# A change to a kernel

A Trainium2 kernel in raw Bass. Each change is traced through the code before it is run; then its result is given, and at the end why.

## The inputs

From the reference program:

~~~python
D_MODEL = 1024
BATCH = 1
SEQ = 256
DEPTH = 2
CHUNK = 128
A_GROUPS = 4
A_GROUP_DIM = 128
A_WIDTH = A_GROUPS * A_GROUP_DIM
B_HEADS = 4
B_HEAD_DIM = 128
B_WIDTH = B_HEADS * B_HEAD_DIM
B_ROT = B_HEAD_DIM // 4
IDX_HEADS = 4
IDX_DIM = 64
IDX_ROT = IDX_DIM // 4
TOPK_MAX = 256
Q_BLOCK = 128
C_WIDTH = 512
CONV_WIDTH = 3
N_BRANCH = 3
D_IN = 2 * A_WIDTH + 3 * B_WIDTH + IDX_HEADS * IDX_DIM + IDX_DIM + IDX_HEADS + 3 * C_WIDTH + N_BRANCH * D_MODEL
N_GROUPS = 4
EXP_PER_GROUP = 8
N_EXPERTS = N_GROUPS * EXP_PER_GROUP
TOP_K_EXP = 2
D_FF_EXPERT = 512
MOE_BLOCK = 128
ROPE_THETA = 500000.0
EPS = 1e-6
NEG = -1e30
kernel_name = "hybrid_gmlp_dsa_shortconv_hiermoe"
_drawn_inputs = setup_inputs
def setup_inputs(seed: int = 0) -> dict:
    key = jax.random.key(seed)
    ks = jax.random.split(key, 20)
    f32 = jnp.float32
    nrm = lambda k, shape, scale: jax.random.normal(k, shape, f32) * scale
    return {
        "x": nrm(ks[0], (BATCH, SEQ, D_MODEL), 1.0),
        "positions": jnp.broadcast_to(jnp.arange(SEQ, dtype=jnp.int32), (BATCH, SEQ)),
        "norm_mix_g": 1.0 + nrm(ks[1], (DEPTH, D_MODEL), 0.02),
        "norm_ffn_g": 1.0 + nrm(ks[2], (DEPTH, D_MODEL), 0.02),
        "norm_final_g": 1.0 + nrm(ks[3], (D_MODEL,), 0.02),
        "w_in": nrm(ks[4], (DEPTH, D_MODEL, D_IN), D_MODEL ** -0.5),
        "gmlp_ws": nrm(ks[5], (DEPTH, A_GROUPS, CHUNK, CHUNK), CHUNK ** -0.5),
        "gmlp_b": 1.0 + nrm(ks[6], (DEPTH, A_GROUPS, CHUNK), 0.02),
        "conv_w": nrm(ks[7], (DEPTH, CONV_WIDTH, C_WIDTH), CONV_WIDTH ** -0.5),
        "w_proj_a": nrm(ks[8], (DEPTH, A_WIDTH, D_MODEL), A_WIDTH ** -0.5),
        "w_proj_b": nrm(ks[9], (DEPTH, B_WIDTH, D_MODEL), B_WIDTH ** -0.5),
        "w_proj_c": nrm(ks[10], (DEPTH, C_WIDTH, D_MODEL), C_WIDTH ** -0.5),
        "w_out": nrm(ks[11], (DEPTH, D_MODEL, D_MODEL), D_MODEL ** -0.5),
        "router_group_w": nrm(ks[12], (DEPTH, D_MODEL, N_GROUPS), D_MODEL ** -0.5),
        "router_group_b": nrm(ks[13], (DEPTH, N_GROUPS), 0.01),
        "router_expert_w": nrm(ks[14], (DEPTH, D_MODEL, N_EXPERTS), D_MODEL ** -0.5),
        "router_expert_b": nrm(ks[15], (DEPTH, N_EXPERTS), 0.01),
        "expert_w_gate": nrm(ks[16], (DEPTH, N_EXPERTS, D_MODEL, D_FF_EXPERT), D_MODEL ** -0.5),
        "expert_w_up": nrm(ks[17], (DEPTH, N_EXPERTS, D_MODEL, D_FF_EXPERT), D_MODEL ** -0.5),
        "expert_w_down": nrm(ks[18], (DEPTH, N_EXPERTS, D_FF_EXPERT, D_MODEL), D_FF_EXPERT ** -0.5),
    }
def setup_inputs(seed=0):
    import zlib
    import numpy as np
    out = dict(_drawn_inputs(seed))
    spreads = {}
    factors = {'norm_final_g': 3.0, 'gmlp_b': 3.575, 'router_group_b': 6.879, 'router_expert_b': 5.078}
    for name, (base, spread) in spreads.items():
        noise = np.random.default_rng([zlib.crc32(name.encode()), seed]).standard_normal(out[name].shape)
        drawn = base * np.exp(spread * noise) if base else spread * noise
        out[name] = __import__('jax').numpy.asarray(drawn.astype(out[name].dtype))
    for name, factor in factors.items():
        out[name] = (out[name] * factor).astype(out[name].dtype)
    return out
~~~

## The kernel

This version passes the check below. Parts that the changes do not touch are left out, as marked.

~~~python
from contextlib import ExitStack
import numpy as np
import concourse.bass as bass
from concourse import mybir
P = 128
ALU = mybir.AluOpType
ACT = mybir.ActivationFunctionType
AX = mybir.AxisListType
F32 = mybir.dt.float32
F32R = mybir.dt.float32r
I32 = mybir.dt.int32
U32 = mybir.dt.uint32
ROPE_THETA = 500000.0
EPS = 1e-6
NEG = -1e30
# ... lines 16 to 21 left out
def build_trunk(nc, x_in, positions, norm_mix_g, norm_ffn_g, norm_final_g, w_in, gmlp_ws, gmlp_b, conv_w,
                w_proj_a, w_proj_b, w_proj_c, w_out, router_group_w, router_group_b,
                router_expert_w, router_expert_b, expert_w_gate, expert_w_up, expert_w_down, out):
    _, S, D = x_in.shape
    DEPTH, _, D_IN = w_in.shape
    NT = S // P
# ... lines 28 to 35 left out
    NG = router_group_w.shape[2]
    NE = router_expert_w.shape[2]
    EPG = NE // NG
    FF = expert_w_gate.shape[3]
    FC = FF // P
    BLK = 64
    QB = P // BLK
    TURNED = P + 2 * 2 * QB
    MAIN_PAIRS = NE // QB
    OVER_BLOCKS = (2 * S) // BLK
    TAB_BLOCKS = OVER_BLOCKS + QB
    MAX_PAIRS = MAIN_PAIRS + OVER_BLOCKS // QB
    assert (S, D, NT, KC, FC) == (256, 1024, 2, 8, 4) and TOPK % 8 == 0 and TOPK <= P
# ... lines 49 to 51 left out
    N_ROUTE = NG + NE
# ... lines 53 to 66 left out
    G_QI, G_Q, G_K, G_V, G_VA, G_U, G_CX, G_CC, G_CB = range(9)
# ... lines 68 to 78 left out
    RESULT = {step: n for n, step in enumerate(STEPS)}
# ... lines 80 to 92 left out
    STAGES = 6
# ... lines 94 to 104 left out
    MAIN_SLOTS = MAIN_PAIRS * PAIR_SLOTS
    LOADS = [sum(1 for n in range(MAIN_SLOTS) if n % SLOTS == s) for s in range(SLOTS)]
    def pair_slot(i, p):
        return (i * PAIR_SLOTS + p) % SLOTS
    LAST = MAIN_PAIRS - 1
    OVER_SLOTS = [pair_slot(LAST, p) for p in range(PAIR_SLOTS)]
# ... lines 111 to 117 stand in the diff
        def sb(name, shape, dt=F32):
            place[name] = -(-nc.sbuf_base // 32) * 32, shape
            return ctx.enter_context(nc.sbuf_tensor(name, shape, dt))
        def rounded(name):
            offset, shape = place[name]
            return nc.alloc_sbuf_tensor_at(name + "_parts", shape, F32R, offset=offset)
# ... lines 124 to 127 left out
        psA, psB, psC, psD = psum("psA"), psum("psB"), psum("psC"), psum("psD")
# ... lines 129 to 143 left out
        selT = sb("selT", [P, NT, P], F32R)[:, :, :]
# ... lines 145 to 191 left out
        hidT = ybT_plain[:, 0:512].rearrange("p (c n) -> p c n", c=FC)
        hid = ybT_plain[:, 512:1024]
        silu = score_work[:, :]
        y_main, y_final = [part[:, :, :].rearrange("p (a h) s -> p a (h s)", a=2) for part in (branch_high[2], branch_low[0])]
# ... lines 196 to 199 left out
        ident = sb("ident", [P, P])
        before = sb("before", [P, P])
# ... lines 202 to 205 left out
        iota = sb("iota", [P, NE])
# ... lines 207 to 213 left out
        rg_all = sb("rg_all", [P, DEPTH, KC, NG])
        re_all = sb("re_all", [P, DEPTH, KC, NE])
        rgb_all = sb("rgb_all", [P, DEPTH, NG])
# ... lines 217 to 233 left out
        wi = sb("wi", [P, NT, IH])
        top8 = sb("top8", [P, 8])
        mx = sb("mx", [P, NT, HEADS])
        den = sb("den", [P, NT, HEADS])
        rden = sb("rden", [P, NT, HEADS])
# ... lines 239 to 249 stand in the diff
        NBL = NE + TAB_BLOCKS
        routing = ycT[:, :, :].rearrange("p m s -> p (m s)")
        taken = [0]
        def part(n):
            taken[0] += n
            return routing[:, taken[0] - n:taken[0]]
        elog = part(NT * NE).rearrange("p (t g e) -> p t g e", t=NT, g=NG)
        em = part(NT * NE).rearrange("p (t g e) -> p t g e", t=NT, g=NG)
        oh0 = part(NT * NE).rearrange("p (t e) -> p t e", t=NT)
        oh1 = part(NT * NE).rearrange("p (t e) -> p t e", t=NT)
# ... lines 260 to 264 left out
        wt_tab = part(NT * NBL).rearrange("p (t b) -> p t b", t=NT)
# ... lines 266 to 297 left out
        pair_freed = sem("pair_freed")
# ... lines 299 to 318 left out
        hidT_ps = sem("hidT_ps")
        scatter_ps = [sem(f"scatter_ps{n}") for n in range(2)]
# ... lines 321 to 339 left out
        route_exp = sem("route_exp")
        trig_act = sem("trig_act")
        selT_act = sem("selT_act")
        silu_act = sem("silu_act")
        hidT_act = sem("hidT_act")
# ... lines 345 to 371 left out
        route_args = sem("route_args")
# ... lines 373 to 379 left out
        y_dve = sem("y_dve")
        x_added = sem("x_added")
# ... lines 382 to 400 left out
        def sync_program(sp):
            for t in range(NT):
                sp.dma_start(x[:, t, :], x_in[0, t * P:(t + 1) * P, :]).then_inc(x_landed, 16)
            for l in range(DEPTH):
# ... lines 405 to 411 left out
                def load_mix(i):
                    if i >= RAWS:
                        wait_used(sp, l, i - RAWS)
                    elif l:
                        sp.wait_ge(pair_freed, ((l - 1) * MAIN_PAIRS + LAST - 1) * STAGES
# ... lines 417 to 444 left out
                def load_ahead(s):
                    if l:
                        sp.wait_ge(pair_freed, done * STAGES)
                    load_main(s)
                for i in range(MIX_SLOTS):
# ... lines 450 to 452 left out
                    if USES[i] == (G_K, 0) and l:
                        sp.wait_ge(pair_freed, done * STAGES)
                    if USES[i] == (G_CX, 0):
                        sp.dma_start(ws_raw[:, :, :], gmlp_ws.rearrange("l g t s -> l t g s")[
                            l:l + 1].rearrange("l t g s -> t (l g) s")).then_inc(ws_landed, 16)
                        sp.dma_start(bs_all[:, :], gmlp_b.rearrange("l g t -> l (g t)")[
                            l:l + 1].to_broadcast([P, WB])).then_inc(ws_landed, 16)
# ... lines 460 to 486 left out
                for n in range(SLOTS, MAIN_SLOTS):
                    i, p = (n - SLOTS) // PAIR_SLOTS, (n - SLOTS) % PAIR_SLOTS
                    if p % QB == 0:
                        sp.wait_ge(pair_freed, (done + i) * STAGES + p // QB + 1)
# ... lines 491 to 497 left out
                with sp.If(over_next > over):
                    with sp.Fori(0, nc.s_assert_within(over_next - over, 0, OVER_BLOCKS // QB)) as i:
                        experts = [sp.value_load(over_i[0:1, bass.ds(i * QB + j, 1)], min_val=0, max_val=NE - 1)
                                   for j in range(QB)]
                        for p in range(PAIR_SLOTS):
                            if p % QB == 0:
                                sp.wait_ge(pair_freed, (done + LAST + i) * STAGES + p // QB + 1)
                                alone(sp)
                            load_part(p, [l * NE + e for e in experts], OVER_SLOTS[p])
            sp.wait_ge(pair_freed, (end - 1) * STAGES + 1)
            sp.dma_start(gfin, norm_final_g.rearrange("(a d) -> a d", a=1).to_broadcast([P, D])).then_inc(gfin_landed, 16)
# ... lines 509 to 512 left out
        def router_loads(sp):
            with nc.allow_non_contiguous_dma(reason="a few gains"):
# ... lines 515 to 518 left out
                sp.dma_start(rgb_all[:, :, :].rearrange("p l n -> p (l n)"),
                              router_group_b.rearrange("(a l) n -> a (l n)", a=1).to_broadcast([P, DEPTH * NG])).then_inc(router_landed, 16)
                sp.dma_start(reb_all[:, :, :].rearrange("p l n -> p (l n)"),
                              router_expert_b.rearrange("(a l) n -> a (l n)", a=1).to_broadcast([P, DEPTH * NE])).then_inc(router_landed, 16)
        def pool_program(pool):
            gp = nc.gpsimd
            gp.memset(ones[:, :], 1.0).then_inc(ones_set, 1)
            gp.memset(ident[:, :], 0.0).then_inc(zeroed, 1)
# ... lines 527 to 549 left out
        def scalar_program(act):
            sc = nc.scalar
# ... lines 552 to 558 left out
            for l in range(DEPTH):
# ... lines 560 to 566 left out
                def mixing_norm():
                    if l:
                        act.wait_ge(pair_freed, start * STAGES)
# ... lines 570 to 576 left out
                    if l == 0:
                        act.wait_ge(setup_link, TRIG_READY)
                        sc.activation(sin[:, :, :], ang[:, 0], ACT.Sin)
                        sc.activation(cos[:, :, :], ang[:, 1], ACT.Sin).then_inc(trig_act, 1)
                    sqrt_table()
                    act.wait_ge(x_landed, 16 * NT)
                    act.wait_ge(x_added, start * 2 + 1)
                    sc.activation(xn[:, 0:D], x[:, 0, :], ACT.Square, accum_out=ss[:, 0:1]).then_inc(ss_act, 1)
                    root_of(0)
                def router_norm():
                    def turned(bank, c, n, t):
                        sc.activation(hT[:, c:c + n, t * P:(t + 1) * P],
                                      bank[:, 0:n * P].rearrange("p (c s) -> p c s", c=n), ACT.Copy).then_inc(routeT_act, 1)
# ... lines 590 to 594 left out
                    sc.activation(xn[:, 0:D], x[:, 0, :], ACT.Square, accum_out=ss[:, 0:1]).then_inc(ss_act, 1)
# ... lines 596 to 605 left out
                def high(*uses):
                    for i in uses:
# ... lines 608 to 610 left out
                        sc.activation(high_and_low(i)[0], mix_slot(i), ACT.Copy).then_inc(high_act, 1)
                def root_of(n):
                    act.wait_ge(inv_dve, l * 3 + n + 1)
                    sc.activation(rstd[:, :], inv[:, :], ACT.Sqrt).then_inc(root, 1)
                def merged_part(half):
                    act.wait_ge(merged_ps, l * 2 + half + 1)
                    sc.activation(merged_high[:, 4 * half:4 * half + 4, :].rearrange("p (b c) s -> p b (c s)", b=2),
                                  (psC, psD)[half][:, :, :], ACT.Copy).then_inc(merged_act, 1)
# ... lines 619 to 621 left out
                def normed(dst, n, func):
                    ps = result(n)
# ... lines 624 to 628 left out
                ps = result(G_QI)
# ... lines 630 to 637 left out
                sc.activation(kiT[:, :], psC[:, 1, 0:S], ACT.Copy).then_inc(idxT_act, 1)
                high(*unit_slots(3))
                normed(k_tok, G_K, ACT.Copy)
                high(unit_slots(4)[0])
                act.wait_ge(score_ps, l * 2 + 1)
                for r in range(2):
                    ins = sc.activation(p0[:, r::2, :], psD[:, r, 0:S].rearrange("p (a s) -> p a s", a=2), ACT.Relu, scale=IDX_SCALE)
                ins.then_inc(rel_act, 1)
                act.wait_ge(score_ps, l * 2 + 2)
                for r in range(2):
                    ins = sc.activation(rel[:, r::2, :], psC[:, r, :].rearrange("p (a s) -> p a s", a=2), ACT.Relu, scale=IDX_SCALE)
                ins.then_inc(rel_act, 1)
                high(unit_slots(4)[1])
                normed(v_tok, G_V, ACT.Copy)
                high(*unit_slots(5))
                act.wait_ge(qT_ps, l + 1)
                sc.activation(qT.rearrange("p (b h) s -> p b (h s)", b=2), psD[:, :, :], ACT.Copy).then_inc(qT_act, 1)
# ... lines 655 to 657 left out
                sc.activation(kT.rearrange("p (b h) s -> p b (h s)", b=2), psC[:, :, :], ACT.Copy).then_inc(kT_act, 1)
                high(*unit_slots(7))
                act.wait_ge(dve_out, l * len(on_dve) + 1 + on_dve.index(G_U))
                sc.activation(uT[:, :, :], uT[:, :, :], ACT.Gelu_apprx_tanh).then_inc(u_act, 1)
                for b, pr, nk in ((0, p0, P), (1, rel, S)):
                    act.wait_ge(exp_args, l * 2 + b + 1)
                    for h in range(HEADS):
                        ins = sc.activation(pr[:, h, 0:nk], pr[:, h, 0:nk], ACT.Exp, bias=mx[:, b, h:h + 1],
# ... lines 666 to 671 left out
                sc.activation(pT[:, 0, :, :].rearrange("p h q -> p (h q)"), psD[:, 1, :], ACT.Copy)
                sc.activation(pT[:, 1:3, :, :].rearrange("p k h q -> p k (h q)"), psC[:, :, :], ACT.Copy).then_inc(pT_act, 1)
                high(*unit_slots(10))
                act.wait_ge(ybT_ps, l + 1)
                sc.activation(ybT[:, :, :].rearrange("p (b h) s -> p b (h s)", b=2), psD[:, :, :], ACT.Copy).then_inc(ybT_act, 1)
                act.wait_ge(wsT_ps, l + 1)
                sc.activation(wsT[:, :, :].rearrange("p h s -> p (h s)"), psC[:, 0, :], ACT.Copy).then_inc(wsT_act, 1)
                act.wait_ge(dve_out, l * len(on_dve) + 1 + on_dve.index(G_CB))
                sc.activation(branch_high[2][:, :, :], ycT[:, :, :], ACT.Copy).then_inc(branch_act, 1)
# ... lines 681 to 689 left out
                sc.activation(ya_high, uT[:, :, :], ACT.Copy).then_inc(branch_act, 1)
# ... lines 691 to 695 left out
                    high(*unit_slots(16 + i))
                merged_part(0)
                high(*unit_slots(19))
                merged_part(1)
                router_norm()
                act.wait_ge(route_args, l + 1)
                sc.activation(ex[:, :, :], ex[:, :, :], ACT.Exp).then_inc(route_exp, 1)
                def y_rounded(g, n, to):
                    sc.activation(to[:, 0, :], psC[:, n, :], ACT.Copy).then_inc(y_act, 1)
                def pair(g, first=False):
                    if not first:
                        act.wait_ge(scatter_ps[0], g)
                        y_rounded(g - 1, 1, y_main)
                    act.wait_ge(selT_ps, g + 1)
                    for j in range(QB):
                        o = slice(j * BLK, (j + 1) * BLK)
                        own = psD[o, 1, P + j:P + j + NT * (TURNED + 2 * QB)].rearrange("p (t n) -> p t n", t=NT)[:, :, 0:2 * QB:QB]
                        sc.activation(w_sum[o, :].rearrange("p (t h) -> p t h", t=NT), own, ACT.Copy, accum_out=slot_w[o, :])
                    sc.activation(selT, psD[:, 1, 0:NT * TURNED].rearrange("p (t n) -> p t n", t=NT)[:, :, 0:P],
# ... lines 715 to 722 stand in the diff
                    y_rounded(g, 0, y_main)
                for i in range(MAIN_PAIRS - 1):
                    pair(start + i, i == 0)
                act.wait_ge(pairs_known, l + 2)
                alone(act)
                over_next = act.value_load(pairs_i[0:1, bass.ds(l + 1, 1)], min_val=0, max_val=(l + 1) * OVER_BLOCKS // QB)
                end = over_next + (l + 1) * MAIN_PAIRS
                with act.Fori(0, nc.s_assert_within(over_next - over + 1, 1, MAX_PAIRS - LAST)) as i:
                    pair(start + LAST + i)
                y_rounded(end - 1, 1, y_final)
            sqrt_table()
            act.wait_ge(x_added, end * 2 + 1)
            sc.activation(xn[:, 0:D], x[:, 0, :], ACT.Square, accum_out=ss[:, 0:1]).then_inc(ss_act, 1)
            act.wait_ge(inv_dve, 3 * DEPTH + 1)
            sc.activation(rstd[:, :], inv[:, :], ACT.Sqrt).then_inc(root, 1)
        def vector_program(dve):
            v = nc.vector
# ... lines 740 to 746 left out
            v.memset(total[:, :], 0.0).then_inc(x_added, 1)
# ... lines 748 to 750 left out
            v.tensor_copy(ident_w[:, 0:P], ident[:, :])
            dve.wait_ge(cols_ps, 1)
            v.tensor_copy(cols[:, :], psD[:, 1, 0:cols.shape[1]]).then_inc(setup_done, 1)
            dve.wait_ge(setup_done, 1)
            def angles():
# ... lines 756 to 760 left out
                setup(v.tensor_scalar(ang[:, 1], ang[:, 2], 1.0 / TWO_PI, ROUND_MAGIC, ALU.mult, ALU.add))
                setup(v.tensor_scalar(ang[:, 1], ang[:, 1], ROUND_MAGIC, None, ALU.subtract))
                setup(v.scalar_tensor_tensor(ang[:, 2], ang[:, 1], -TWO_PI_HI, ang[:, 2], ALU.mult, ALU.add))
                setup(v.scalar_tensor_tensor(ang[:, 2], ang[:, 1], -TWO_PI_MID, ang[:, 2], ALU.mult, ALU.add))
                setup(v.scalar_tensor_tensor(ang[:, 2], ang[:, 1], -TWO_PI_LO, ang[:, 2], ALU.mult, ALU.add))
# ... lines 766 to 768 left out
                setup(v.tensor_scalar(ang[:, 1], ang[:, 1], -1.0, float(np.pi / 2), ALU.mult, ALU.add))
                assert count[0] == TRIG_READY
            def variance(src, scale, step):
                step(v.tensor_scalar(var[:, :], src, scale, EPS, ALU.mult, ALU.add))
                v.reciprocal(inv[:, :], var[:, :]).then_inc(inv_dve, 1)
            def newton_step(n, step, result=rstd):
# ... lines 775 to 777 left out
                step(v.tensor_scalar(newton[:, :], newton[:, :], -0.5, 1.5, ALU.mult, ALU.add))
                return v.tensor_tensor(result[:, :], rstd[:, :], newton[:, :], ALU.mult)
            for l in range(DEPTH):
                linked = [0]
                def link(ins, wait_alone=False):
                    linked[0] += 1
                    ins.then_inc(dve_link, 1)
                    dve.wait_ge(dve_link, l * DVE_MIX + linked[0])
                    if wait_alone:
                        alone(dve)
                def low(*uses):
                    for i in uses:
                        dve.wait_ge(high_act, l * MIX_SLOTS + i + 1)
                        high_part, low_part = high_and_low(i)
                        v.tensor_tensor(low_part, mix_slot(i), high_part, ALU.subtract).then_inc(low_dve, 1)
                def parameters():
                    dve.wait_ge(router_landed, 16 * (3 + 2 * DEPTH))
                    v.tensor_copy(g_ffn[:, :], g_ffn_all[:, bass.ds(l, 1), :].rearrange("p l c -> p (l c)"))
                    gain = cols[:, FFN_COLS + l * KC:FFN_COLS + (l + 1) * KC].unsqueeze(2)
                    v.tensor_tensor(r_w[:, :, 0:NG], rg_all[:, l], gain.to_broadcast([P, KC, NG]), ALU.mult)
                    v.tensor_tensor(r_w[:, :, NG:], re_all[:, l], gain.to_broadcast([P, KC, NE]), ALU.mult)
                    v.tensor_copy(r_b[:, 0:NG], rgb_all[:, bass.ds(l, 1), :].rearrange("p l n -> p (l n)"))
                    v.tensor_copy(r_b[:, NG:], reb_all[:, bass.ds(l, 1), :].rearrange("p l n -> p (l n)")).then_inc(layer_params, 1)
# ... lines 801 to 857 left out
                v.tensor_copy(rstd_row[:, :], psD[:, 1, 0:S]).then_inc(row_dve, 1)
# ... lines 859 to 907 left out
                for b, pr, nk in ((0, p0, P), (1, rel, S)):
                    dve.wait_ge(exp_act, l * 2 + b + 1)
                    link(v.reciprocal(rden[:, b, :], den[:, b, :]))
                    v.tensor_tensor(pr[:, :, 0:nk], pr[:, :, 0:nk],
                                    rden[:, b, :].unsqueeze(2).to_broadcast([P, HEADS, nk]), ALU.mult).then_inc(probs, 1)
# ... lines 913 to 925 left out
                ps = result(G_CC)
                v.tensor_tensor(zz, ps[:, :, :].rearrange("p b (m s) -> p b m s", m=2), zz, ALU.mult).then_inc(dve_out, 1)
# ... lines 928 to 938 left out
                ps = result(G_CB)
# ... lines 940 to 943 left out
                v.tensor_tensor(yb_low.rearrange("p (b h) s -> p b (h s)", b=2), psD[:, :, :],
                                ybT[:, :, :].rearrange("p (b h) s -> p b (h s)", b=2), ALU.subtract).then_inc(branch_low_dve, 1)
                dve.wait_ge(branch_act, l * 2 + 1)
                v.tensor_tensor(branch_low[2][:, :, :], ycT[:, :, :], branch_high[2][:, :, :], ALU.subtract).then_inc(branch_low_dve, 1)
# ... lines 948 to 955 left out
                for b in range(2):
                    ins = v.tensor_tensor(biased[:, b, :].rearrange("p (h t s) -> p h t s", h=2, t=NT),
                                          psC[:, b, :].rearrange("p (h t s) -> p h t s", h=2, t=NT),
                                          bs_all[:, b * 2 * P:(b + 1) * 2 * P].rearrange("p (h s) -> p h s", h=2).unsqueeze(2)
                                          .to_broadcast([P, 2, NT, P]), ALU.add)
# ... lines 961 to 964 left out
                v.tensor_tensor(branch_low[0][:, :, :], uT[:, :, :], ya_high, ALU.subtract).then_inc(branch_low_dve, 1)
                low(*unit_slots(13))
                def merged_part(half):
                    dve.wait_ge(merged_act, l * 2 + half + 1)
                    v.tensor_tensor(merged_low[half].rearrange("p (b c) s -> p b (c s)", b=2), (psC, psD)[half][:, :, :],
                                    merged_high[:, 4 * half:4 * half + 4, :].rearrange("p (b c) s -> p b (c s)", b=2),
                                    ALU.subtract).then_inc(merged_low_dve, 1)
                for half in range(2):
                    dst = merged[:, :, 512 * half:512 * half + 512]
                    t2 = tmp[:, :].rearrange("p (b n) -> p b n", b=2)
                    for i, branch in enumerate(BRANCHES):
# ... lines 976 to 986 left out
                        if i:
                            ins = v.tensor_tensor(dst, dst, t2, ALU.add)
# ... lines 989 to 1002 left out
                for half in range(2):
# ... lines 1004 to 1006 left out
                    v.tensor_tensor(dst[:, 0, :], dst[:, 0, :], (psA, psB)[n % 2][:, 0, :], ALU.add).then_inc(x_mixed, 1)
                    v.tensor_tensor(dst[:, 1, :], dst[:, 1, :], result(n)[:, 1, :], ALU.add).then_inc(dve_out, 1)
                dve.wait_ge(dve_out, (l + 1) * len(on_dve))
                router_norm()
                lg = psB[:, :, 0:N_ROUTE]
                for t in range(NT):
                    dve.wait_ge(route_ps, l * 2 + t + 1)
                    v.scalar_tensor_tensor(elog[:, t].rearrange("p g e -> p (g e)"), lg[:, t, NG:], rstd[:, t:t + 1],
                                           r_b[:, NG:], ALU.mult, ALU.add)
                    ins = v.scalar_tensor_tensor(glog[:, t, 0:NG], lg[:, t, 0:NG], rstd[:, t:t + 1], r_b[:, 0:NG], ALU.mult, ALU.add)
                link(ins, True)
                for t in range(NT):
                    ins = v.max(gtop[:, t, :], glog[:, t, :])
                link(ins, True)
# ... lines 1021 to 1055 stand in the diff
                    v.tensor_tensor(sel, pos_tab[:, :, bass.ds(blk, QB)].unsqueeze(3).to_broadcast([P, NT, QB, BLK]),
                                    iota_b, ALU.is_equal).then_inc(sel_ready, 1)
                def choose_weights(i):
                    blk = i * QB
                    v.tensor_copy(ident_w[:, P:].rearrange("p (t h j) -> p t h j", t=NT, h=2),
                                  wt_parts[:, :, :, bass.ds(blk, QB)]).then_inc(pair_w_ready, 1)
                def weight_parts(cols):
                    link(v.tensor_copy(wt_parts[:, :, 0, cols], wt_tab[:, :, cols]))
                    link(v.tensor_tensor(wt_parts[:, :, 1, cols], wt_tab[:, :, cols], wt_parts[:, :, 0, cols], ALU.subtract))
                dve.wait_ge(rank_ps, l + 1)
# ... lines 1066 to 1071 stand in the diff
                    for b in range(2):
                        dve.wait_ge(gather_ps, g * 2 + b + 1)
                        v.tensor_tensor(xT[:, 4 * b:4 * b + 4, :], psA[:, b, :].rearrange("p (c n) -> p c n", c=4),
                                              g_ffn[:, 4 * b:4 * b + 4].unsqueeze(2).to_broadcast([P, 4, P]), ALU.mult).then_inc(xT_done, 1)
# ... lines 1076 to 1090 stand in the diff
                    choose_weights(i + 1)
                def pair_rest(g, gather_next, beside_down=None):
                    dve.wait_ge(pair_freed, g * STAGES + 4)
                    dve.wait_ge(silu_act, g + 1)
# ... lines 1095 to 1100 stand in the diff
                def pair_count():
                    nb = S // BLK - 1
                    link(v.tensor_tensor(beyond[:, :, :], psD[:, 0, 2 * NE:3 * NE].unsqueeze(2).to_broadcast([P, NE, nb]),
                                         thresholds[:, :].unsqueeze(1).to_broadcast([P, NE, nb]), ALU.is_gt))
                    link(v.tensor_reduce(cumA[:, 16:], beyond[:, :, :], AX.X, ALU.add))
                    link(v.tensor_reduce(total[:, :], cumA[:, 16:], AX.X, ALU.add))
                    link(v.tensor_scalar(npair[:, :], bidx[:, 0:OVER_BLOCKS:QB], total[:, 0:1], None, ALU.is_lt))
                    link(v.tensor_reduce(total[:, :], npair[:, :], AX.X, ALU.add))
                    link(v.scalar_tensor_tensor(pairs_f[:, :], total[:, :], 0.0, pairs_f[:, :], ALU.add, ALU.add))
                    v.tensor_copy(pairs_i[:, bass.ds(l + 1, 1)], pairs_f[:, :]).then_inc(pairs_known, 1)
                def overflow_experts():
                    src, dst = cumA, cumB
                    for s in (1, 2, 4, 8, 16):
                        link(v.tensor_tensor(dst[:, 16:], src[:, 16:], src[:, 16 - s:16 + NE - s], ALU.add))
                        src, dst = dst, src
                    cum = src[:, 16:].unsqueeze(1).to_broadcast([P, TAB_BLOCKS, NE])
                    link(v.tensor_tensor(over1, cum, bidx[:, :].unsqueeze(2).to_broadcast([P, TAB_BLOCKS, NE]), ALU.is_le))
                    v.tensor_reduce(over_e[:, :], over1, AX.X, ALU.add)
                    link(v.tensor_tensor(over2, over1, cum, ALU.mult))
                    link(v.tensor_reduce(over_prev[:, :], over2, AX.X, ALU.max))
                    link(v.tensor_tensor(over_prev[:, :], bidx[:, :], over_prev[:, :], ALU.subtract))
                    v.tensor_scalar(over_prev[:, :], over_prev[:, :], 1.0, float(BLK), ALU.add, ALU.mult)
                    v.tensor_scalar(over_i[:, :], over_e[:, :], float(NE - 1), None, ALU.min).then_inc(over_known, 1)
                def overflow_tables():
                    link(v.tensor_tensor(over1, iota[:, :].unsqueeze(1).to_broadcast([P, TAB_BLOCKS, NE]),
                                         over_e[:, :].unsqueeze(2).to_broadcast([P, TAB_BLOCKS, NE]), ALU.is_equal))
                    for t in range(NT):
                        link(v.tensor_tensor(over2, over1, pos_tab[:, t:t + 1, 0:NE].to_broadcast([P, TAB_BLOCKS, NE]), ALU.mult))
                        link(v.tensor_reduce(over_r[:, :], over2, AX.X, ALU.add))
                        v.tensor_tensor(pos_tab[:, t, NE:], over_r[:, :], over_prev[:, :], ALU.subtract)
                        link(v.tensor_tensor(over2, over1, wt_tab[:, t:t + 1, 0:NE].to_broadcast([P, TAB_BLOCKS, NE]), ALU.mult))
                        link(v.tensor_reduce(wt_tab[:, t, NE:], over2, AX.X, ALU.add))
                    weight_parts(slice(NE, NBL))
                gathered(start)
                choose_next(0, start)
# ... lines 1136 to 1152 stand in the diff
                dve.wait_ge(x_added, end * 2 + 1)
                assert linked[0] == DVE_MIX, f"DVE_MIX = {linked[0]}"
            link_n = [0]
            def last(ins):
                link_n[0] += 1
                ins.then_inc(final_link, 1)
                dve.wait_ge(final_link, link_n[0])
            last(v.tensor_tensor_reduce(xn[:, D:2 * D], x[:, 1, :], x[:, 1, :], 1.0, 0.0, ALU.mult, ALU.add, ss[:, 1:2]))
            dve.wait_ge(ss_act, 2 * DEPTH + 1)
            variance(ss[:, :], 1.0 / D, last)
            last(newton_step(3 * DEPTH + 1, last))
# ... lines 1164 to 1167 left out
        def tensor_program(pe):
            te = nc.tensor
            pe.wait_ge(ones_set, 1)
            for _ in range(9):
                te.matmul(psC[:, 0, 0:P], ones[:, :], ones[:, :], start=True, stop=True)
# ... lines 1173 to 1175 left out
            te.transpose(psD[:, 1, 0:n_rows], rows[:, :], ident[0:n_rows, 0:n_rows]).then_inc(cols_ps, 1)
            for l in range(DEPTH):
                over = over_next if l else 0
                done = over + l * MAIN_PAIRS
# ... lines 1180 to 1183 left out
                def product(o, xs, ws, weights_stationary, start, stop):
                    for i, (a, b) in enumerate(TERMS):
                        first, second = (ws[b], xs[a]) if weights_stationary else (xs[a], ws[b])
                        ins = te.matmul(o, first, second, start=start and i == 0, stop=stop and i == len(TERMS) - 1)
# ... lines 1188 to 1195 left out
                def spin(n):
                    for _ in range(n):
                        te.matmul(psD[:, 1, 0:P], ones[:, :], before[:, :], start=True, stop=True)
                def route_transposes(bank, cs, t):
                    for k, c in enumerate(cs):
                        ins = te.transpose(bank[:, k * P:(k + 1) * P], x[:, t, c * P:(c + 1) * P], ident[:, :])
                    ins.then_inc(routeT_ps, 1)
                def route(half, t):
                    for c in range(4 * half, 4 * half + 4):
                        ins = te.matmul(psB[:, t, 0:N_ROUTE], hT[:, c, t * P:(t + 1) * P], r_w[:, c, :],
                                        start=c == 0, stop=c == KC - 1)
                    return ins
                def norm_transposes():
                    pe.wait_ge(x_landed, 16 * NT)
                    pe.wait_ge(x_added, done * 2 + 1)
                    for b in range(4):
                        ps = (psC, psD)[b // 2]
# ... lines 1213 to 1219 left out
                def group(step):
                    n = N_IDX if step == G_QI else WB
                    ps = (psA, psB)[RESULT[step] % 2]
# ... lines 1223 to 1281 left out
                def head_transposes(src, ps, ready, freed, done_sem):
# ... lines 1283 to 1338 left out
                head_transposes(q_tok, psD, q_roped, lambda: pe.wait_ge(rel_act, l * 2 + 1), qT_ps)
# ... lines 1340 to 1353 left out
                def merged_transposes(half):
                    pe.wait_ge(merged_done, l * 2 + half + 1)
                    for c in range(4):
                        for t in range(NT):
                            o = (c % 2) * S + t * P
                            ins = te.transpose((psC, psD)[half][:, c // 2, o:o + P],
                                               merged[:, t, (4 * half + c) * P:(4 * half + c + 1) * P], ident[:, :])
                    ins.then_inc(merged_ps, 1)
                def project(branch, half):
# ... lines 1363 to 1366 left out
                    for t in range(NT):
                        for c in range(4):
                            ins = product((psA, psB)[n % 2][:, t, :],
# ... lines 1370 to 1380 left out
                for part in range(2):
                    for half in range(2):
# ... lines 1383 to 1388 left out
                        for t in range(NT):
                            for c in range(4):
                                m = 4 * part + c
                                o = slice(t * P, (t + 1) * P)
                                ins = product((psA, psB)[n % 2][:, t, :], [merged_high[:, m, o], merged_low[part][:, c, o]],
# ... lines 1394 to 1407 left out
                route_transposes(psD[:, 0, :], range(4, 8), 0)
# ... lines 1409 to 1413 left out
                route_transposes(psD[:, 1, :], (4, 5), 1)
# ... lines 1415 to 1418 left out
                pe.wait_ge(routeT_dve, l + 1)
                route(1, 1).then_inc(route_ps, 1)
                spin(15)
                pe.wait_ge(members, l + 1)
                for o, w, t, start, stop in ((0, before_r, 0, True, True), (1, ones_r, 0, True, False), (1, before_r, 1, False, True),
# ... lines 1424 to 1430 stand in the diff
                    if s in OVER_SLOTS:
                        count = count + over
                    pe.wait_ge(landed[s], count * 16)
                    return s
                def gather(b):
                    for c in range(4 * b, 4 * b + 4):
                        for t in range(NT):
                            o = t * D + c * P
                            ins = te.matmul(psA[:, b, (c % 4) * P:(c % 4 + 1) * P], xn[:, o:o + P],
                                            sel_plain[:, t, :], start=t == 0, stop=t == NT - 1)
                    ins.then_inc(gather_ps, 1)
                def gate_up(i, k, tail):
                    half, o = k // 2, k % 2
                    at = [expert_arrived(i, k * QB + j, tail) for j in range(QB)]
                    for c in range(4):
                        for j in range(QB):
                            w = slot(at[j], SLOT).rearrange("p (c n) -> p c n", c=4)
                            ins = te.matmul(psB[j * BLK:(j + 1) * BLK, o, :], xT[:, 4 * half + c, j * BLK:(j + 1) * BLK], w[:, c, :],
                                            start=half == 0 and c == 0, stop=half == 1 and c == 3)
                    ins.then_inc(pair_freed, 1)
                def down(i, k, tail):
                    at = [expert_arrived(i, (4 + k) * QB + j, tail) for j in range(QB)]
                    for c in range(2):
                        for n in range(2):
                            for j in range(QB):
                                w = slot(at[j], SLOT).rearrange("p (c n) -> p c n", c=2)
                                ins = te.matmul(psC[j * BLK:(j + 1) * BLK, n, :], hidT[:, 2 * k + c, j * BLK:(j + 1) * BLK],
                                                w[:, c, n * 512:(n + 1) * 512], start=k == 0 and c == 0, stop=k == 1 and c == 1)
                    ins.then_inc(pair_freed, 1)
                def scatter(g, n, last=False):
                    ps = psB if last and n else psA
                    y = y_final if last and n else y_main
                    if n == 0:
                        pe.wait_ge(selT_act, g + 1)
                    elif not last:
                        pe.wait_ge(x_added, g * 2 + 2)
                    pe.wait_ge(y_dve, g * 2 + n + 1)
                    for t in range(NT):
                        te.matmul(ps[:, t, :], selT[:, t, :], y[:, 0, :], start=True, stop=False)
                        ins = te.matmul(ps[:, t, :], selT[:, t, :], y[:, 1, :], start=False, stop=True)
                    ins.then_inc(scatter_ps[n], 1)
                def pair(g, i, first, gather_next, tail=False):
                    pe.wait_ge(xT_done, g * 2 + 1)
                    gate_up(i, 0, tail)
                    pe.wait_ge(xT_done, g * 2 + 2)
# ... lines 1476 to 1482 stand in the diff
                        ins = te.matmul(psD[:, 1, t * TURNED:(t + 1) * TURNED], sel[:, t].rearrange("p j n -> p (j n)"), ident_w[:, :],
                                        start=True, stop=True)
                    ins.then_inc(selT_ps, 1)
                    gate_up(i, 2, tail)
                    gate_up(i, 3, tail)
                    if gather_next:
# ... lines 1489 to 1502 stand in the diff
                gather(0)
                gather(1)
                for i in range(MAIN_PAIRS - 1):
                    pair(done + i, i, i == 0, i < LAST - 1)
                pe.wait_ge(pairs_known, l + 2)
                alone(pe)
                over_next = pe.value_load(pairs_i[0:1, bass.ds(l + 1, 1)], min_val=0, max_val=(l + 1) * OVER_BLOCKS // QB)
                end = over_next + (l + 1) * MAIN_PAIRS
                with pe.Fori(0, nc.s_assert_within(over_next - over + 1, 1, MAX_PAIRS - LAST)) as i:
                    g = done + LAST + i
                    pe.wait_ge(sel_ready, g + l + 1)
                    pe.wait_ge(x_added, g * 2 - 1)
                    gather(0)
                    gather(1)
                    pair(g, i, False, False, tail=True)
                for n in range(2):
                    scatter(end - 1, n, last=True)
# ... lines 1520 to 1551 left out
~~~

## The check

Each version is built for the chip and then run in the instruction-level simulator with its race detector on. The run must end, and the outputs must be finite and agree with the reference within bounds. A version can fail by a data race, a semaphore race, a deadlock, NaN or inf, wrong values, a read of memory that it has not written, or a refusal by the build. The simulator fills memory that was never written with NaN and refuses most reads of bytes that still belong to an earlier tile.

## Change 1, to the kernel above

~~~diff
--- before.py
+++ after.py
@@ -111,7 +111,7 @@
     assert len(set(OVER_SLOTS)) == PAIR_SLOTS
     def words_of(i):
         return 4 * N_IDX if USES[i][0] == G_QI else SLOT
-    DVE_MIX = 121
+    DVE_MIX = 120
     TRIG_READY = 11
     with ExitStack() as ctx:
         place = {}
@@ -239,11 +239,9 @@
         glog = sb("glog", [P, NT, 8])
         gtop = sb("gtop", [P, NT, 8])
         gtop_i = sb("gtop_i", [P, NT, 8], U32)
-        gidx = sb("gidx", [P, NT])
         gpen = sb("gpen", [P, NT, NG])
         etop = sb("etop", [P, NT, 8])
         etop_i = sb("etop_i", [P, NT, 8], U32)
-        eidx = sb("eidx", [P, NT, 2])
         ex = sb("ex", [P, NT, NG + 1])
         tw = sb("tw", [P, NT, 2])
         gsum = sb("gsum", [P, NT])
@@ -715,8 +713,10 @@
                                   ACT.Copy).then_inc(selT_act, 1)
                     act.wait_ge(pair_freed, g * STAGES + 3)
                     sc.activation(silu, psB[:, 0, :], ACT.Silu).then_inc(silu_act, 1)
-                    act.wait_ge(hidT_ps, g + 1)
-                    sc.activation(hidT.rearrange("p c n -> p (c n)"), psD[:, 0, :], ACT.Copy).then_inc(hidT_act, 1)
+                    for k in range(2):
+                        act.wait_ge(hidT_ps, g * 2 + k + 1)
+                        sc.activation(hidT[:, 2 * k:2 * k + 2, :].rearrange("p c n -> p (c n)"), (psD, psB)[k][:, 0, 0:2 * P],
+                                      ACT.Copy).then_inc(hidT_act, 1)
                     act.wait_ge(pair_freed, g * STAGES + STAGES)
                     if not first:
                         act.wait_ge(scatter_ps[1], g)
@@ -1021,35 +1021,24 @@
                 for t in range(NT):
                     ins = v.max_index(gtop_i[:, t, :], gtop[:, t, :], glog[:, t, :])
                 link(ins)
-                v.tensor_tensor(ex[:, :, 0:NG], glog[:, :, 0:NG], gtop[:, :, 0:1].to_broadcast([P, NT, NG]), ALU.subtract)
-                link(v.tensor_copy(gidx[:, :], gtop_i[:, :, 0]))
-                for t in range(NT):
-                    ins = v.tensor_scalar(gpen[:, t, :], iota[:, 0:NG], gidx[:, t:t + 1], NEG, ALU.not_equal, ALU.mult)
-                link(ins)
-                link(v.tensor_tensor(em[:, :, :, :].rearrange("p t g e -> p (t g) e"), elog[:, :, :, :].rearrange("p t g e -> p (t g) e"),
-                                     gpen[:, :, :].rearrange("p t g -> p (t g)").unsqueeze(2).to_broadcast([P, NT * NG, EPG]),
-                                     ALU.add), True)
+                link(v.tensor_tensor(gpen[:, :, :], iota[:, 0:NG].unsqueeze(1).to_broadcast([P, NT, NG]),
+                                     gtop_i[:, :, 0:1].to_broadcast([P, NT, NG]), ALU.not_equal))
+                link(v.scalar_tensor_tensor(em[:, :, :, :].rearrange("p t g e -> p (t g) e"),
+                                            gpen[:, :, :].rearrange("p t g -> p (t g)").unsqueeze(2).to_broadcast([P, NT * NG, EPG]), NEG,
+                                            elog[:, :, :, :].rearrange("p t g e -> p (t g) e"), ALU.mult, ALU.add), True)
                 for t in range(NT):
                     ins = v.max(etop[:, t, :], em[:, t].rearrange("p g e -> p (g e)"))
                 link(ins, True)
                 for t in range(NT):
                     ins = v.max_index(etop_i[:, t, :], etop[:, t, :], em[:, t].rearrange("p g e -> p (g e)"))
                 link(ins)
-                v.tensor_tensor(ex[:, :, NG:NG + 1], etop[:, :, 1:2], etop[:, :, 0:1], ALU.subtract).then_inc(route_args, 1)
-                link(v.tensor_copy(eidx[:, :, :], etop_i[:, :, 0:2]))
                 for k, oh in ((0, oh0), (1, oh1)):
                     ins = v.tensor_tensor(oh[:, :, :], iota[:, :].unsqueeze(1).to_broadcast([P, NT, NE]),
-                                          eidx[:, :, k:k + 1].to_broadcast([P, NT, NE]), ALU.is_equal)
+                                          etop_i[:, :, k:k + 1].to_broadcast([P, NT, NE]), ALU.is_equal)
                 link(ins)
                 v.tensor_tensor(member[:, :, :], oh0[:, :, :], oh1[:, :, :], ALU.add).then_inc(members, 1)
-                dve.wait_ge(route_exp, l + 1)
-                link(v.tensor_reduce(gsum[:, :], ex[:, :, 0:NG], AX.X, ALU.add))
-                link(v.scalar_tensor_tensor(tw[:, :, 1:2], ex[:, :, NG:NG + 1], 1.0, gsum[:, :].unsqueeze(2), ALU.add, ALU.mult))
-                link(v.reciprocal(tw[:, :, 0:1], tw[:, :, 1:2]))
-                link(v.tensor_tensor(tw[:, :, 1:2], tw[:, :, 0:1], ex[:, :, NG:NG + 1], ALU.mult))
-                v.tensor_tensor(oh0[:, :, :], oh0[:, :, :], tw[:, :, 0:1].to_broadcast([P, NT, NE]), ALU.mult)
-                link(v.tensor_tensor(oh1[:, :, :], oh1[:, :, :], tw[:, :, 1:2].to_broadcast([P, NT, NE]), ALU.mult))
-                v.tensor_tensor(wt_tab[:, :, 0:NE], oh0[:, :, :], oh1[:, :, :], ALU.add)
+                v.tensor_tensor(ex[:, :, 0:NG], glog[:, :, 0:NG], gtop[:, :, 0:1].to_broadcast([P, NT, NG]), ALU.subtract)
+                v.tensor_tensor(ex[:, :, NG:NG + 1], etop[:, :, 1:2], etop[:, :, 0:1], ALU.subtract).then_inc(route_args, 1)
                 def choose(i, g):
                     blk = i * QB
                     iota_b = slots1[:, :].unsqueeze(1).unsqueeze(1).to_broadcast([P, NT, QB, BLK])
@@ -1066,6 +1055,14 @@
                 rk = psD[:, 0, 0:2 * NE].rearrange("p (t e) -> p t e", t=NT)
                 link(v.scalar_tensor_tensor(pos_tab[:, :, 0:NE], rk, 1.0, member[:, :, :], ALU.add, ALU.mult))
                 choose(0, start)
+                dve.wait_ge(route_exp, l + 1)
+                link(v.tensor_reduce(gsum[:, :], ex[:, :, 0:NG], AX.X, ALU.add))
+                link(v.scalar_tensor_tensor(tw[:, :, 1:2], ex[:, :, NG:NG + 1], 1.0, gsum[:, :].unsqueeze(2), ALU.add, ALU.mult))
+                link(v.reciprocal(tw[:, :, 0:1], tw[:, :, 1:2]))
+                link(v.tensor_tensor(tw[:, :, 1:2], tw[:, :, 0:1], ex[:, :, NG:NG + 1], ALU.mult))
+                v.tensor_tensor(oh0[:, :, :], oh0[:, :, :], tw[:, :, 0:1].to_broadcast([P, NT, NE]), ALU.mult)
+                link(v.tensor_tensor(oh1[:, :, :], oh1[:, :, :], tw[:, :, 1:2].to_broadcast([P, NT, NE]), ALU.mult))
+                link(v.tensor_tensor(wt_tab[:, :, 0:NE], oh0[:, :, :], oh1[:, :, :], ALU.add))
                 weight_parts(slice(0, NE))
                 choose_weights(0)
                 def gathered(g):
@@ -1076,15 +1073,17 @@
                 def y_rest(g, n, to):
                     dve.wait_ge(y_act, g * 2 + n + 1)
                     v.tensor_tensor(to[:, 1, :], psC[:, n, :], to[:, 0, :], ALU.subtract).then_inc(y_dve, 1)
+                def add_half(g, n, ps):
+                    dve.wait_ge(scatter_ps[n], g + 1)
+                    to = x[:, :, n * 512:(n + 1) * 512]
+                    v.tensor_tensor(to, to, ps[:, :, :], ALU.add).then_inc(x_added, 1)
                 def add_rows(g, last=False):
                     if last:
                         y_rest(g, 1, y_final)
-                    for n in range(2):
-                        dve.wait_ge(scatter_ps[n], g + 1)
-                        to = x[:, :, n * 512:(n + 1) * 512]
-                        v.tensor_tensor(to, to, (psB if last and n else psA)[:, :, :], ALU.add).then_inc(x_added, 1)
-                        if n == 0 and not last:
-                            y_rest(g, 1, y_main)
+                    add_half(g, 0, psA)
+                    if not last:
+                        y_rest(g, 1, y_main)
+                    add_half(g, 1, psB if last else psA)
                 def choose_next(i, g):
                     dve.wait_ge(selT_ps, g + 1)
                     choose(i + 1, g + 1)
@@ -1095,6 +1094,8 @@
                     v.scalar_tensor_tensor(hid, silu, slot_w, psB[:, 1, :], ALU.mult, ALU.mult).then_inc(hid_done, 1)
                     if gather_next:
                         gathered(g + 1)
+                    else:
+                        add_half(g - 1, 1, psA)
                     if beside_down:
                         beside_down()
                     y_rest(g, 0, y_main)
@@ -1136,17 +1137,22 @@
                 pair_count()
                 overflow_experts()
                 pair_rest(start, True, overflow_tables)
-                for i in range(1, MAIN_PAIRS - 1):
+                for i in range(1, MAIN_PAIRS - 2):
                     add_rows(start + i - 1)
                     choose_next(i, start + i)
-                    pair_rest(start + i, i < MAIN_PAIRS - 2)
+                    pair_rest(start + i, True)
+                add_half(start + LAST - 2, 0, psA)
+                y_rest(start + LAST - 2, 1, y_main)
+                choose_next(LAST - 1, start + LAST - 1)
+                pair_rest(start + LAST - 1, False)
                 dve.wait_ge(pairs_known, l + 2)
                 alone(dve)
                 over_next = dve.value_load(pairs_i[0:1, bass.ds(l + 1, 1)], min_val=0, max_val=(l + 1) * OVER_BLOCKS // QB)
                 end = over_next + (l + 1) * MAIN_PAIRS
                 with dve.Fori(0, nc.s_assert_within(over_next - over + 1, 1, MAX_PAIRS - LAST)) as i:
                     gathered(start + i + MAIN_PAIRS - 1)
-                    add_rows(start + i + MAIN_PAIRS - 2)
+                    add_half(start + i + MAIN_PAIRS - 2, 0, psA)
+                    y_rest(start + i + MAIN_PAIRS - 2, 1, y_main)
                     choose_next(i + MAIN_PAIRS - 1, start + i + MAIN_PAIRS - 1)
                     pair_rest(start + i + MAIN_PAIRS - 1, False)
                 add_rows(end - 1, last=True)
@@ -1424,7 +1430,7 @@
                                              (2, ones_r, 0, True, False), (2, ones_r, 1, False, True)):
                     ins = te.matmul(psD[:, 0, o * NE:(o + 1) * NE], w[:, :], member[:, t, :], start=start, stop=stop)
                 ins.then_inc(rank_ps, 1)
-                spin(4)
+                spin(3)
                 def expert_arrived(i, p, tail):
                     s = OVER_SLOTS[p] if tail else pair_slot(i, p)
                     count = l * LOADS[s] + (LOADS[s] + i if tail else (i * PAIR_SLOTS + p) // SLOTS + 1)
@@ -1476,7 +1482,7 @@
                     if not first:
                         scatter(g - 1, 0)
                     gate_up(i, 1, tail)
-                    if not first:
+                    if gather_next and not first:
                         scatter(g - 1, 1)
                     pe.wait_ge(pair_w_ready, g + l + 1)
                     for t in range(NT):
@@ -1489,14 +1495,17 @@
                         pe.wait_ge(sel_ready, g + l + 2)
                         pe.wait_ge(x_added, g * 2 + 1)
                         gather(0)
+                    else:
+                        scatter(g - 1, 1)
                     pe.wait_ge(hid_done, g + 1)
-                    for c in range(FC):
-                        ins = te.transpose(psD[:, 0, c * P:(c + 1) * P], hid[:, c::FC], ident[:, :])
-                    ins.then_inc(hidT_ps, 1)
+                    for k in range(2):
+                        for c in (2 * k, 2 * k + 1):
+                            ins = te.transpose((psD, psB)[k][:, 0, c % 2 * P:(c % 2 + 1) * P], hid[:, c::FC], ident[:, :])
+                        ins.then_inc(hidT_ps, 1)
                     if gather_next:
                         gather(1)
-                    pe.wait_ge(hidT_act, g + 1)
                     for k in range(2):
+                        pe.wait_ge(hidT_act, g * 2 + k + 1)
                         down(i, k, tail)
                 pe.wait_ge(xn_act, l + 1)
                 pe.wait_ge(sel_ready, done + l + 1)
~~~

### Trace

1. The diff in order.
- DVE_MIX goes from 121 to 120.
- SBUF tensors gidx and eidx are removed.
- ACT copies hidT in two halves, from psD[:,0,0:256] and psB[:,0,0:256]. hidT_ps and hidT_act then count 2 per pair.
- DVE routing reads gtop_i and etop_i (U32) directly. gpen is a 0/1 mask, NEG is applied in em, and ex is written after member.
- The weight chain (gsum, tw, oh0, oh1, wt_tab) moves behind choose(0, start).
- add_rows is split into add_half. pair_rest with gather_next False adds half 1 of g-1 after hid_done.
- The DVE main loop ends at MAIN_PAIRS-3. Pair LAST-1 and the tail use add_half and y_rest.
- PE: spin(4) becomes spin(3). scatter(g-1, 1) moves behind gate_up 3 when gather_next is False.
- PE: the hid transposes are split over psD and psB, and the hidT_act wait moves into the down loop.

2. Link count. The gidx, gpen and em links were 3 and are now 2. The eidx link is gone. wt_tab gains one link, and the other moved links keep their number. 121 - 1 - 1 + 1 = 120, which the assert accepts.

3. Routing operands. `iota[:, 0:NG]...` against `gtop_i[:, :, 0:1]...` with not_equal: VectorE computes in fp32 and converts integer inputs, exact below 2^24, and the indices are under 32. Both inputs are in SBUF. The max_index writes are followed by `link(ins)`. gpen is linked before em. em = gpen * NEG + elog gives elog for the chosen group and about -1e30 elsewhere, as before. etop_i is linked before the one-hots. Nothing in the printed lines still names gidx or eidx.

4. Does delaying route_args stall anything? ACT needs only `act.wait_ge(route_args, l + 1)` and then signals route_exp. DVE signals members first, waits rank_ps, runs choose(0), then waits route_exp. PE goes from members to rank_ps without needing route_exp. pair_w_ready is needed only after gate_up 1. There is no cycle. oh0 and oh1 are scaled after member has been formed, and the linked steps between complete that read. weight_parts reads wt_tab behind its new link.

5. hidT halves. With g = 0, PE raises hidT_ps to 1 and 2, ACT waits for 1 and 2, and down(0) and down(1) wait for hidT_act 1 and 2. For g = 15 the values are 31 and 32. Each half is 256 columns, inside one bank.
Is psB[:,0] free when transposed into? Silu reads it before silu_act, hid waits silu_act, and PE waits `hid_done, g + 1`: free. The next gate_up there follows hidT_act g*2+2, so ACT has read it. While ACT reads psD bank 0, PE writes psB bank 0: different banks. The older hidT contents are held by ACT's wait on `pair_freed, g * STAGES + STAGES` in the preceding pair, which covers both downs.

6. DVE and PE schedules by pair. MAIN_PAIRS = 16, LAST = 15. On PE, i = 0..14, and gather_next is `i < LAST - 1`, so it is False at 14 and in every tail trip. On DVE, pair 0 is True, the loop 1..13 is True, then pair 14 and the tail are False. They agree.

7. x_added arithmetic. The first memset gives 1, and each pair adds 2. For layer 0, pair 14: add_half(13, 0) brings 28. PE's scatter(13, 1) waits `g * 2 + 2` = 28, satisfied. It also waits y_dve 28, given by y_rest(13, 1). DVE then passes choose_next (selT_ps 15) and hid_done, and waits scatter_ps[1] >= 14. PE issues that scatter before waiting hid_done. No deadlock. add_half(13, 1) brings 29, and the tail gather for g = 15 waits `g * 2 - 1` = 29, so psA is drained. The same holds for later trips.

8. y_main and psC under the delayed scatter. ACT's y_rounded(g, 0, y_main) comes after `scatter_ps[1], g`, so y_main of g-1 survives. down(g) on PE is queued after scatter(g-1, 1), which waited for y_dve 2g, so psC[:,1] has been read. Both hold.

9. selT is the scatter's other operand. Does it survive the move? It is one buffer: `selT = sb("selT", [P, NT, P], F32R)[:, :, :]`. Its writer is ACT in pair(g): after `act.wait_ge(selT_ps, g + 1)` it runs `sc.activation(selT, psD[:, 1, ...` ending in `then_inc(selT_act, 1)`. Formerly scatter(g-1, 1) stood in front of the selT matmuls on PE. MATMULs complete in program order by the Trainium skill's TensorE page, so selT_ps g+1 implied that both scatters of g-1 had finished with the old selT.
Now take g = 14. PE order: scatter(13, 0), gate_up 1, no scatter, the psD[:,1] matmuls with selT_ps to 15, gate_up 2, gate_up 3, scatter(13, 1). ACT has already done y_rounded(13, 1), sees selT_ps 15, does the slot_w activations and overwrites selT with pair 14's selection. PE's scatter(13, 1) then reads `selT[:, t, :]`, meant to be pair 13's.

10. Does any wait order those two? scatter with n = 1 and not last waits x_added 28 and y_dve 28 only. `pe.wait_ge(selT_act, g + 1)` is in the n == 0 branch, and there asked only for 14. y_dve 28 follows y_act 28, which ACT raises before its selT write, so it does not cover that write. ACT's wait on `pair_freed, g * STAGES + 3` and on scatter_ps[1] come after the selT write. The gate_up waits in between concern weight slots; expert_arrived waits for `landed[s]`, DMA loads. Neither write-before-read nor read-before-write is enforced.

11. Consequence. The accesses are unordered on the same SBUF bytes for pair 14 and each tail pair of each layer. By likely timing ACT's write lands during gate_up 2 and 3, so half 1 of pair 13 would be scattered to pair 14's rows: wrong values as well. The race exists on every schedule, and the detector meets it before the output comparison.

12. Remaining places. The final scatter(end-1, 0) waits y_dve end*2-1, from y_rest(end-1, 0), queued on DVE after add_half(end-2, 1): psA is drained. scatter(end-1, 1, last) uses psB after ACT's hidT reads. spin(3) writes only psD bank 1, as four did. These hold.

13. Weighing. Counts, waits and operands hold except selT. The moved scatter lost the queue order that protected the single selT buffer, with no semaphore in its place. The forecast is a data race between ACT's selT write and PE's scatter(g-1, 1), first at pair 14 of layer 0; wrong values would follow from the same fault.

Verdict before the run: it fails with a data race (chance of passing: 4 in 100).

### Result

The version failed with a data race.

~~~text
RaceCondition: Single-core race (core 0)
READ(selT) without proper synchronization with prior op WRITE(selT) which is Activation instruction #232, but this READ is only synchronized with Activation instructions through #229.
Prior Instruction I-2014 : ACT Activation out=[dt.float32r@selT_set:[[256, 128], [1, 256]]] in=[dt.float32@psD_set+512:[[1024, 128], [136, 2], [1, 128]], 0, 1, 0] func=ActivationFunctionType.Copy  update:S[selT_act]++1
Current Instruction I-7768 :  PE Matmult wait:S[y_dve]>=28 out=[dt.float32@psA_set:[[1024, 128], [1, 512]]] in=[dt.float32r@rel_parts_95_set:[[1024, 128], [1, 512]], dt.float32r@selT_set:[[256, 128], [1, 128]]] start_tensor_calc=True stop_tensor_calc=False tile_size=(128, 128) tile_position=(0, 0) 
~~~

## Trying a fix

Steps 9 and 10 found it: write #232 is pair 14's selT, while `wait:S[y_dve]>=28` reaches only Activation #229, likely `y_rounded(13, 1)`. The repair must hold that write until scatter(g-1, 1) ends; waiting in ACT serves main and tail pairs alike, and keeps the moved scatter.

~~~diff
--- before.py
+++ after.py
@@ -710,4 +710,6 @@
                         own = psD[o, 1, P + j:P + j + NT * (TURNED + 2 * QB)].rearrange("p (t n) -> p t n", t=NT)[:, :, 0:2 * QB:QB]
                         sc.activation(w_sum[o, :].rearrange("p (t h) -> p t h", t=NT), own, ACT.Copy, accum_out=slot_w[o, :])
+                    if not first:
+                        act.wait_ge(scatter_ps[1], g)
                     sc.activation(selT, psD[:, 1, 0:NT * TURNED].rearrange("p (t n) -> p t n", t=NT)[:, :, 0:P],
                                   ACT.Copy).then_inc(selT_act, 1)
~~~

scatter_ps[1] reaches g only when scatter(g-1, 1) has read selT, so the write follows the read. That scatter needs x_added 2g and y_dve 2g, both reachable from ACT work already done, and it precedes PE's hid_done wait: no cycle. The first pair of a layer follows the last scatters in PE order. What remains is a fault in the tail, in layer 1 or in the values that the early stop hid. Chance of passing: 90 in 100.

The patched version passed the check.

The run confirms that ACT's wait on `scatter_ps[1]` cures the race; the patched version was not run on a chip. For pairs 1 to 13 of a layer, PE order already gave this. In pair 14 and the tail it also holds `silu` behind scatter(g-1, 1), an overlap given up. The selT copy could instead stand behind the hidT copies, after the same wait there, which the patch leaves redundant.

## Why change 1 failed

The deciding rule is in the code and the message: a buffer that one engine reads may be overwritten by another engine only after its last reader is known to have ended. Before the change no semaphore said so directly. `scatter(g - 1, 1)` stood ahead of the selection matmuls on PE, and matmuls complete in program order (the Trainium skill's TensorE page).

A chip could be harmed as well: nothing there orders these two accesses, so the scatter may use pair 14's selection for pair 13's rows (not run).

The trace in hindsight. The forecast before the first run was right, and steps 9 and 10 decided it. The recounts hold: 121 - 1 - 1 + 1 = 120, `x_added` 28 and then 29, `selT_act` 14 in the n == 0 branch. The wrong values of step 11 rest on assumed timing; the run stopped at the race and did not show them. The patched version leaves the DVE and PE orders of steps 4, 6, 7 and 12 as they were, which settles those doubts for the simulator only.

To carry over. When an instruction moves later in one engine's queue past the one that signals another engine, list every operand it reads, not just its output. Check that whatever another engine next writes over each operand is still ordered after the moved instruction, by a wait on it or on something that completes only after it.
